# A change to a kernel

A Trainium2 kernel in Tile for eight cores. Each change is traced through the code before it is run; then its result is given, and at the end why.

## The inputs

From the reference program:

~~~python
D_MODEL = 1024
BATCH = 1
SEQ = 512
DEPTH = 2
GRID_W = 64
CTX_LEN = 256
D_MIX = D_MODEL
N_GROUPS_MIX = 4
GROUP_W = D_MIX // N_GROUPS_MIX
D_FF = 4 * D_MODEL
NORM_EPS = 1e-6
GN_EPS = 1e-5
CONV_K = 31
CONV_NORM_GROUPS = 4
RW_HEAD = 64
RW_HEADS = GROUP_W // RW_HEAD
RW_DECAY_LORA = 64
RW_A_LORA = 64
RW_GATE_LORA = 128
RW_LNX_EPS = 64e-5
POOL_WINDOWS = (2, 4, 8, 16)
POOL_CH = GROUP_W // len(POOL_WINDOWS)
MLA_HEADS = 4
MLA_NOPE = 64
MLA_ROPE = 32
MLA_V = 64
MLA_Q_RANK = 256
MLA_KV_RANK = 128
ROPE_BASE = 10000.0
Q_BLOCK = 128
N_CONV_IN = 2 * GROUP_W
N_POOL_IN = GROUP_W
N_Q_IN = MLA_Q_RANK
N_RW_IN = 3 * GROUP_W + RW_GATE_LORA + 2 * RW_DECAY_LORA + 2 * RW_A_LORA
N_KV_IN = MLA_KV_RANK + MLA_ROPE
OFF_POOL = N_CONV_IN
OFF_Q = OFF_POOL + N_POOL_IN
OFF_RW = OFF_Q + N_Q_IN
OFF_KV = OFF_RW + N_RW_IN
P_IN = OFF_KV + N_KV_IN
RW_R = 0
RW_K = GROUP_W
RW_V = 2 * GROUP_W
RW_G = 3 * GROUP_W
RW_W = RW_G + RW_GATE_LORA
RW_A = RW_W + 2 * RW_DECAY_LORA
~~~

The reference program's inputs, by name, type and shape, before any split over the cores:

~~~text
x: bfloat16 [1, 512, 1024]
c: bfloat16 [1, 1024]
ctx: bfloat16 [1, 256, 1024]
c_ctx: bfloat16 [1024]
ada_w: bfloat16 [2, 1024, 6144]
ada_b: bfloat16 [2, 6144]
norm1_g: bfloat16 [2, 1024]
norm2_g: bfloat16 [2, 1024]
w_in: bfloat16 [2, 1024, 2336]
w_out: bfloat16 [2, 1024, 1024]
conv_dw: bfloat16 [2, 31, 256]
conv_db: bfloat16 [2, 256]
conv_gn_g: bfloat16 [2, 256]
conv_gn_b: bfloat16 [2, 256]
conv_pw: bfloat16 [2, 256, 256]
pool_w: bfloat16 [2, 4, 64, 64]
pool_scale: bfloat16 [2, 256]
rw_mu_prev: bfloat16 [2, 1152]
rw_mu_next: bfloat16 [2, 1152]
rw_w0: bfloat16 [2, 2, 256]
rw_w2: bfloat16 [2, 2, 64, 256]
rw_a0: bfloat16 [2, 2, 256]
rw_a2: bfloat16 [2, 2, 64, 256]
rw_g2: bfloat16 [2, 128, 256]
rw_kk: bfloat16 [2, 256]
rw_ka: bfloat16 [2, 256]
rw_rk: bfloat16 [2, 4, 64]
rw_lnx_g: bfloat16 [2, 256]
rw_lnx_b: bfloat16 [2, 256]
mla_qn_g: bfloat16 [2, 256]
mla_wuq: bfloat16 [2, 256, 384]
mla_kvn_g: bfloat16 [2, 128]
mla_wukv: bfloat16 [2, 128, 512]
mlp_w1: bfloat16 [2, 1024, 4096]
mlp_w2: bfloat16 [2, 4096, 1024]
final_g: bfloat16 [1024]
~~~

## The kernel

This version passes the check below. Parts that the changes do not touch are left out, as marked.

~~~python
import contextlib
import numpy as np
import ml_dtypes
import concourse.bass as bass
from concourse import mybir
F = mybir.ActivationFunctionType
A = mybir.AluOpType
AX = mybir.AxisListType
BF = mybir.dt.bfloat16
F32 = mybir.dt.float32
G8 = [list(range(8))]
ALL8 = ("core_a", "core_b", "hbm")
HD = ("core_a", "core_b")
CDEC = 0.5 * float(np.exp(-0.5))
def input_shard_spec():
    return {
        "x": (None, ALL8, None),
        "ctx": (None, ALL8, None),
        "ada_w": (None, None, ALL8),
        "ada_b": (None, ALL8),
        "mlp_w1": (None, None, ALL8),
        "mlp_w2": (None, ALL8, None),
# ... lines 23 to 65 left out
def bc(ap, axis, n):
    a = ap.unsqueeze(axis)
    shp = list(a.shape)
    shp[axis] = n
    return a.broadcast_to(shp)
def kernel(tc, ins, outs):
    nc = tc.nc
    V, S, P, T, DQ = nc.vector, nc.scalar, nc.gpsimd, nc.tensor, nc.sync
# ... lines 74 to 79 left out
    QS = [slice(0, 64), slice(64, 128)]
    MAN = {mybir.EngineType.PE, mybir.EngineType.DVE, mybir.EngineType.Activation, mybir.EngineType.Pool}
    MAN2 = {mybir.EngineType.PE, mybir.EngineType.DVE, mybir.EngineType.Activation}
    SYNC = mybir.DependencyInfo(mybir.DependencyClass.Sync, mybir.DependencyReason.DATA)
    hd64 = (pid // 2) * 64
    d64 = (pid % 2) * 64
    with tc.sbuf_pool(name="sb", bufs=1) as sb, tc.psum_pool(name="pA", bufs=4) as pA, \
            tc.psum_pool(name="pB", bufs=2) as pB, tc.psum_pool(name="pC", bufs=2) as pC:
        def st(name, shape, dt=BF, tag=None):
            return sb.tile(list(shape), dt, name=name, tag=tag or name)
        def pa(dt=F32):
            return pA.tile([128, 512 if dt == F32 else 1024], dt, tag="a", name="psa")
        def pb(dt=F32):
            return pB.tile([128, 512 if dt == F32 else 1024], dt, tag="b", name="psb")
        def pc(dt=F32):
            return pC.tile([128, 512 if dt == F32 else 1024], dt, tag="c", name="psc")
        def mm(out, lhsT, rhs, start=True, stop=True):
            return T.matmul(out, lhsT, rhs, start=start, stop=stop, skip_group_check=True)
        def tr(out, in_, ident):
            return T.transpose(out, in_, ident)
        def act(out, in_, f, **k):
            return S.activation(out, in_, f, **k)
        def tt(out, a, b, op, eng=None):
            return (eng or V).tensor_tensor(out=out, in0=a, in1=b, op=op)
        def ts(out, a, s1, s2, op0, op1=A.bypass, eng=None):
            return (eng or V).tensor_scalar(out, a, s1, s2, op0, op1)
        def stt(out, a, s, b, op0, op1):
            return V.scalar_tensor_tensor(out=out, in0=a, scalar=s, in1=b, op0=op0, op1=op1)
        def exchange(pairs):
            with tc.collective(replica_groups=G8, shared_outs=[o for o, _, _ in pairs], sems=1) as cc:
                (recv,) = cc.sems
                inc = 0
                for o, i, k in pairs:
                    inc += cc.remote_dma_broadcast_einops(o, i, remote_sem=recv, **k)
                cc.wait_inc(recv, inc, acquire=[o for o, _, _ in pairs])
        cin = st("cin", [16, 128])
        DQ.dma_start(out=cin[0:8, :], in_=ins["c"][0].rearrange("(k p) -> k p", p=128))
        S.dma_start(out=cin[8:16, :], in_=ins["c_ctx"][:].rearrange("(k p) -> k p", p=128))
        ident = st("ident", [128, 128])
        S.dma_start(out=ident[:], in_=id_d[:, :])
        r128 = lambda ap: ap.rearrange("l (k p) -> k l p", p=128)
        RA = st("prowA", [32, 2, 128])
# ... lines 122 to 125 left out
        S.dma_start(out=RA[16:22], in_=r128(ins["ada_b"]))
        S.dma_start(out=RA[0:8], in_=r128(ins["norm1_g"]))
        S.dma_start(out=RA[8:16], in_=r128(ins["norm2_g"]))
# ... lines 129 to 133 left out
        P.dma_start(out=cb[:], in_=cb_d[bass.ds(pid, 1)].rearrange("a p f -> (a p) f"))
        cf = st("cf", [128, 259], F32)
        P.dma_start(out=cf[:], in_=cf_d[bass.ds(pid, 1)].rearrange("a p f -> (a p) f"))
        TRI = cb[:, 0:128]
# ... lines 138 to 142 left out
        dsel = cf[:, 0:2]
# ... lines 144 to 149 left out
        ones_c = st("ones_c", [128, 1])
# ... lines 151 to 166 left out
        def load_params():
            R = st("prow", [85, 2, 128])
# ... lines 169 to 197 left out
        def load_in(l, dep=None, part=0):
            if part != 2:
                W = {}
# ... lines 201 to 203 left out
            else:
                W = W0
# ... lines 206 to 213 left out
        def later(dep, out, in_):
            d = DQ.dma_start(out=out, in_=in_)
            if dep is not None:
                tc.add_manual_dep(d.ins, dep.ins.name, SYNC, reason="weights behind the exchange")
# ... lines 218 to 227 left out
        SW = {}
# ... lines 229 to 235 left out
        SEG = ((0, 0, 64), (1, 64, 96))
        def load_poolw():
            for g in range(4):
                o = 64 * (g % 2)
                DQ.dma_start(out=SW["poolw"][o:o + 64, :, g // 2, o:o + 64], in_=ins["pool_w"][:, g].rearrange("l p c -> p l c"))
        def conv_diags(l, eng):
            cvd = st("cvd", [128, 62, 64])
            for j in range(0, 62, 16):
                n = min(16, 62 - j)
                tt(cvd[:, j:j + n, :], bc(I2, 1, n), bc(pars[:, l, j:j + n], 2, 64), A.mult, eng=eng)
            return cvd
        def load_cp(l, W):
            wi = ins["w_in"][l].rearrange("(k p) c -> p k c", p=128)
            W["cp"] = st("w_cp", [128, 8, 768], tag="big2")
            for k in range(0, 8, 4):
                DQ.dma_start(out=W["cp"][:, k:k + 4, :], in_=wi[:, k:k + 4, 0:768])
        def load_mix(l, W, dep):
            W["wukv"] = st("wukv", [128, 512])
            later(dep, W["wukv"][:], ins["mla_wukv"][l])
            W["wuq"] = st("wuq", [128, 2, 384])
            later(dep, W["wuq"][:], ins["mla_wuq"][l].rearrange("(k p) c -> p k c", p=128))
            W["g2"] = st("g2", [128, 256])
            later(dep, W["g2"][:], ins["rw_g2"][l])
            W["pw"] = st("pw", [128, 2, 256])
            later(dep, W["pw"][:], ins["conv_pw"][l].rearrange("(k p) c -> p k c", p=128))
        def load_out(l, W, dep):
            W["out"] = st("w_out", [128, 8, 1024])
            wo = ins["w_out"][l].rearrange("(k p) c -> p k c", p=128)
            for k in range(0, 8, 2):
                later(dep, W["out"][:, k:k + 2, :], wo[:, k:k + 2, :])
        def load_mlp(l, W, dep):
            W["w1"] = st("w1", [128, 8, 512])
            w1 = ins["mlp_w1"][l].rearrange("(k p) c -> p k c", p=128)
            W["w2"] = st("w2", [128, 4, 1024])
            w2 = ins["mlp_w2"][l].rearrange("(k p) c -> p k c", p=128)
            for k in range(2):
                later(dep, W["w1"][:, 4 * k:4 * k + 4, :], w1[:, 4 * k:4 * k + 4, :])
            for k in range(2):
                later(dep, W["w2"][:, 2 * k:2 * k + 2, :], w2[:, 2 * k:2 * k + 2, :])
        mines = {}
        def ada(l):
            if l == 0:
                aw = aw0
            else:
                aw = aw1["t"]
            p = pb()
            for m in range(6):
                if m == 4:
                    yield
                for k in range(8):
                    mm(p[:, 4 * m:4 * m + 4], aw[:, k, 128 * m:128 * m + 128], svec[:, :, k], start=(k == 0), stop=(k == 7))
            mine = st("mod_mine", [128, 6, 2], F32)
# ... lines 288 to 299 left out
        def gap():
            if gaps:
                gaps.pop(0)()
        def rms_rep(n, pool=pa, a=0):
            sq = st("sq", [128, 8, 96])
            act(sq[:, :, 0:n], x[:, :, a:a + n], F.Square)
            p = pool()
            for k in range(8):
                mm(p[0:n, 0:1], sq[:, k, 0:n], ones_c[:], start=(k == 0), stop=(k == 7))
# ... lines 309 to 319 left out
        def norm_mod(dst, pieces, gmi, m6, jb, n, done, lo=None, split=False):
            engs = {0: V, 1: P}
            xg = st("xg", [128, 8, 96], F32, tag="YB")
            def pre(segs):
                for s, a, b in segs:
                    tt(xg[:, :, a:b], x[:, :, a:b], bc(gmi[:, :, s], 2, b - a), A.mult, eng=engs[s])
            if not split:
                pre([sg for sg in SEG if sg[1] < n])
                R = rms_rep(n)
            for i, pc in enumerate(pieces):
                if split:
                    pre(pc)
                    a0 = pc[0][1]
                    R = rms_rep(pc[0][2] - a0, pa, a0)
# ... lines 334 to 343 left out
            return last
        def resid(po, m0, nm, a0, pc, m6, jg, rt, eng=None):
            for s, a, b in pc:
                t = rt[:, m0:m0 + nm, a:b]
                tt(t, po[:, :, a - a0:b - a0], bc(m6[:, jg, m0:m0 + nm, s], 2, b - a), A.mult)
            for s, a, b in pc:
                xs = x[:, m0:m0 + nm, a:b]
                last = tt(xs, xs, rt[:, m0:m0 + nm, a:b], A.add, eng=eng)
            return last
        def layer(l, W, m6, gm, hooks):
            NT = 96 if l == 0 else 64
            HT = NT // 2
# ... lines 356 to 358 left out
            NB = 3 if l == 0 else 2
            dgs = [st(f"dgs{g}", [128, 3, 64]) for g in range(3)]
            def mk_dgs(g):
                c0 = st(f"c0_{g}", [128, 1], F32)
                tt(c0[:], muc(g, 0), muc(g, 1), A.add)
                ts(c0[:], c0[:], -1.0, 1.0, A.mult, A.add)
                for s, col in ((0, muc(g, 0)), (1, c0[:]), (2, muc(g, 1))):
                    if g == 2:
                        ts(dgs[g][:, s, :], I2, col, hmask, A.mult, A.mult)
                    else:
                        ts(dgs[g][:, s, :], I2, col, None, A.mult)
# ... lines 370 to 377 left out
            def fm(ps, j, w):
                for k in range(8):
                    wk = w(k)
                    if len(wk.shape) == 2:
                        mm(ps[:, 96 * j:96 * j + 96], wk, h[:, k, :], start=(k == 0), stop=(k == 7))
                    else:
                        for a in range(2):
                            mm(ps[64 * a:64 * a + 64, 96 * j:96 * j + 96], wk[:, a], h[:, k, :], start=(k == 0), stop=(k == 7))
# ... lines 386 to 423 left out
            tt(rs2[:], ssv[:], mhalf[0:96, 0:2], A.pow, eng=P)
            def rope(dst, src, nh, n, tmpname, eng=V):
                t1 = st(tmpname + "a", [96, nh, 32], F32)
                t2 = st(tmpname + "b", [96, nh, 32], F32)
                tt(t1[0:n], src, bc(cosT[0:n], 1, nh), A.mult, eng=eng)
                for a in range(2):
                    for j in range(2):
                        o, q_ = 16 * a + 8 * j, 16 * a + 8 * (1 - j)
                        tt(t2[0:n, :, o:o + 8], src[:, :, q_:q_ + 8], bc(sinT[0:n, o:o + 8], 1, nh), A.mult, eng=eng)
                tt(dst, t1[0:n], t2[0:n], A.add, eng=eng)
            def stack(dst, src, lo_at, eng=V):
                hi = [j for j in range(3) if j != lo_at]
                for j in hi:
                    eng.tensor_copy(dst[:, :, j, :], src)
                tt(dst[:, :, lo_at, :], src, dst[:, :, hi[0], :], A.subtract, eng=eng)
            kv = {}
            def kv_thread():
                krf = st("krf", [96, 1, 32], F32)
                rope(krf[:], pq[0:96, 384:416].unsqueeze(1), 1, 96, "kr")
                kst = st("kst", [96, 1, 3, 32])
                stack(kst[:], krf[:], 2)
                yield
                qkn = st("qkn", [96, 384], F32)
                ts(qkn[:, 0:256], pq[0:96, 0:256], rs2[:, 0:1], None, A.mult)
                ts(qkn[:, 256:384], pq[0:96, 256:384], rs2[:, 1:2], None, A.mult)
                pt = pb()
                for i in range(3):
                    tr(pt[:, 96 * i:96 * i + 96], qkn[:, 128 * i:128 * i + 128], identf[0:96, 0:96])
                QN = st("QN", [128, 3, 2, 96])
                yield
                qg = st("qg", [128, 3, 96], F32, tag="s2")
                tt(qg[:], pt[:, 0:288].rearrange("p (i t) -> p i t", t=96), bc(par[:, 70:73], 2, 96), A.mult)
                S.copy(QN[:, :, 0, :], qg[:])
                tt(QN[:, :, 1, :], qg[:], QN[:, :, 0, :], A.subtract, eng=P)
                yield
                pt = pb(BF)
                tr(pt[0:96, 0:96], kst[:, 0].rearrange("p a c -> p (a c)"), ident[0:96, 0:96])
                tr(pt[0:96, 128:256], QN[:, 2, 0, :], ident[:])
                krm = st("krm", [96, 96])
                S.copy(krm[:], pt[0:96, 0:96])
                ctm = st("ctm", [96, 128])
                S.copy(ctm[:], pt[0:96, 128:256])
                yield
                ckv = st("ckv", [128, 8, 2, 96])
                ckt = st("ckt", [96, 8, 128])
                krT = st("krT", [96, 8, 96])
                exchange([(ckv[:], QN[:, 2], dict(repeat="R p a t -> S p R a t")),
                          (krT[:], krm[:], dict(repeat="R p t -> S p R t")),
                          (ckt[:], ctm[:], dict(repeat="R p t -> S p R t"))])
                kv["t"] = QN, ckv, ckt, krT
            def own_thread():
                tcg = st("tcg", [128, 192], F32)
                act(tcg[:], p3_[:, 192:384], F.Tanh, scale=0.5)
                stt(own[:, 0:2, :].rearrange("p a t -> p (a t)"), tcg[:], 1.0, p3_[:, 0:192], A.add, A.mult)
                yield
                p4_ = pc()
                for a in range(2):
                    fm(p4_, a, lambda k: W["cp"][:, k, 512 + 128 * a:640 + 128 * a])
                fm(p4_, 2, lambda k: wr[:, k, 768:896])
                S.copy(own[:, 2:5, :].rearrange("p a t -> p (a t)"), p4_[:, 0:288])
                exchange([(Eall[:, 1:9], own[:], dict(repeat="R p f t -> S p R f t"))])
# ... lines 485 to 505 left out
            def pool_thread():
                def nslot(s, a):
                    return Eall[:, bass.ds(pid + s, 1), :, a:a + 15].rearrange("p o f t -> p (o f) t")
                P.tensor_copy(u5[:, :, 0, 15:62], own[:, :, 0:47])
                P.tensor_copy(u5[:, :, 1, 0:47], own[:, :, 17:64])
                P.tensor_copy(u5[:, :, 0, 0:15], nslot(0, 49))
                P.tensor_copy(u5[:, :, 1, 47:62], nslot(2, 0))
                if NB == 3:
                    P.tensor_copy(u5[:, :, 2, 15:47], own[:, :, 64:96])
                    P.tensor_copy(u5[:, :, 2, 0:15], nslot(0, 81))
                    P.tensor_copy(u5[:, :, 2, 47:62], nslot(2, 64))
                yield
                s2 = st("s2", [128, 2, 3, 62], F32)
                s4 = st("s4", [128, 2, 3, 62], F32, tag="sq")
                s8 = st("s8", [128, 3, 62], F32, tag="s8")
                win = st("win", [128, 2, 3, 32], F32)
                for a in range(2):
                    tt(s2[:, a, 0:NB, 1:62], up[:, a, 0:NB, 0:61], up[:, a, 0:NB, 1:62], A.add, eng=P)
                    tt(s4[:, a, 0:NB, 2:61], s2[:, a, 0:NB, 1:60], s2[:, a, 0:NB, 3:62], A.add, eng=P)
                tt(s8[:, 0:NB, 4:59], s4[:, 1, 0:NB, 2:57], s4[:, 1, 0:NB, 6:61], A.add, eng=P)
                P.tensor_copy(win[0:64, 0, 0:NB], s2[0:64, 0, 0:NB, 15:47])
                P.tensor_copy(win[64:128, 0, 0:NB], s4[64:128, 0, 0:NB, 15:47])
                P.tensor_copy(win[0:64, 1, 0:NB], s8[0:64, 0:NB, 15:47])
                tt(win[64:128, 1, 0:NB], s8[64:128, 0:NB, 11:43], s8[64:128, 0:NB, 19:51], A.add, eng=P)
                yield
                dl = st("dl", [128, 2, 3, 32])
                ypl = st("ypl", [128, 2, 96])
                for a in range(2):
                    iv = invc[:, a, 0:NT].rearrange("p (b t) -> p b t", t=32)
                    tt(win[:, a, 0:NB], win[:, a, 0:NB], iv, A.mult, eng=P)
                    tt(dl[:, a, 0:NB], win[:, a, 0:NB], up[:, a, 0:NB, 15:47], A.subtract, eng=P)
                yield
                pp = pa()
                for a in range(2):
                    mm(pp[:, 96 * a:96 * a + NT], W["poolw"][:, a, :], dl[:, a, 0:NB].rearrange("p b t -> p (b t)"))
                for a in range(2):
                    act(ypl[:, a, 0:NT], pp[:, 96 * a:96 * a + NT], F.Copy, scale=par[:, 68 + a:69 + a])
                yd["ypl"] = ypl
                yield
                cg = st("cg", [128, 1], F32)
                tt(cg[:], muc(3, 0), muc(3, 1), A.add)
                ts(cg[:], cg[:], -1.0, 1.0, A.mult, A.add)
                zg = st("zg", [128, 3, 32], F32)
                ts(zg[:, 0:NB], pgs[:, 0:NB, 15:47], cg[:], None, A.mult)
                stt(zg[:, 0:NB], pgs[:, 0:NB, 14:46], muc(3, 0), zg[:, 0:NB], A.mult, A.add)
                stt(zg[:, 0:NB], pgs[:, 0:NB, 16:48], muc(3, 1), zg[:, 0:NB], A.mult, A.add)
                tg = st("tg", [128, 96], F32)
                act(tg[:, 0:NT], zg[:, 0:NB].rearrange("p b t -> p (b t)"), F.Tanh, scale=0.5)
                yield
                sgt = st("sgt", [128, 96])
                ts(sgt[:, 0:NT], tg[:, 0:NT], 0.5, 0.5, A.mult, A.add)
                yield
                pgt = pa()
                for a in range(2):
                    mm(pgt[:, 96 * a:96 * a + NT], W["g2"][:, 128 * a:128 * a + 128], sgt[:, 0:NT])
                gate = st("gate", [128, 2, 96])
                S.copy(gate[:, :, 0:NT], pgt[:, 0:192].rearrange("p (h t) -> p h t", t=96)[:, :, 0:NT])
                yd["gate"] = gate
            def conv_thread():
                cv = st("cv", [128, 2, 96])
                pcv = pc()
                for a in range(2):
                    for j in range(31):
                        for q in QS:
                            mm(pcv[q, 96 * a:96 * a + NT], hooks["cvd"][q, 2 * j + a, :], uc[q, a, 0:NB, j:j + 32], start=(j == 0), stop=(j == 30))
                        if j % 6 == 5:
                            yield
                for a in range(2):
                    act(cv[:, a, 0:NT], pcv[:, 96 * a:96 * a + NT], F.Identity, scale=0.5, bias=par[:, 62 + a:63 + a])
                yd["cv"] = True
                yield
                pt = pa(BF)
                for a in range(2):
                    tr(pt[0:NT, 128 * a:128 * a + 128], cv[:, a, 0:NT], ident[:])
                yield
                xh = yield from groupnorm(pt[0:NT, 0:256], 1e-5, "cg_")
                yield
                pt2 = pa(BF)
                for a in range(2):
                    tr(pt2[:, 96 * a:96 * a + NT], xh[0:NT, 128 * a:128 * a + 128], ident[0:NT, 0:NT])
                gh = st("gh", [128, 4], F32)
                ts(gh[:], par[:, 64:68], 0.5, None, A.mult)
                yield
                zc = st("zc", [128, 2, 96], F32)
                tcv = st("tcv", [128, 2, 96], F32)
                scv = st("scv", [128, 2, 96])
                for a in range(2):
                    o = pt2[:, 96 * a:96 * a + NT]
                    act(zc[:, a, 0:NT], o, F.Identity, scale=gh[:, a:a + 1], bias=gh[:, 2 + a:3 + a])
                    act(tcv[:, a, 0:NT], o, F.Tanh, scale=gh[:, a:a + 1], bias=gh[:, 2 + a:3 + a])
                    stt(scv[:, a, 0:NT], tcv[:, a, 0:NT], 1.0, zc[:, a, 0:NT], A.add, A.mult)
                yield
                ycv = st("ycv", [128, 2, 96])
                for m in range(2):
                    pcv = pa()
                    for a in range(2):
                        mm(pcv[:, 0:NT], W["pw"][:, a, 128 * m:128 * m + 128], scv[:, a, 0:NT], start=(a == 0), stop=(a == 1))
                    S.copy(ycv[:, m, 0:NT], pcv[:, 0:NT])
                yd["ycv"] = ycv
            def att_thread():
# ... lines 606 to 615 left out
                def hilo(dst, ps, direct=False):
                    if direct:
                        S.copy(dst[0], ps)
                        tt(dst[1], ps, dst[0], A.subtract)
                        return
                    f = st("hlf", [128, 2, 96], F32, tag="tcg")
                    S.copy(f[:, :, 0:NT], ps)
                    S.copy(dst[0], f[:, :, 0:NT])
                    tt(dst[1], f[:, :, 0:NT], dst[0], A.subtract, eng=P)
                yield
                pqn = pb()
                for hh in range(4):
                    o = 64 * (hh % 2)
                    n_ = 0
                    for k in range(2):
                        for a in range(2):
                            mm(pqn[o:o + 64, 96 * (hh // 2):96 * (hh // 2) + NT], wq4[:, k, hh, 0:64], QN[:, k, a, 0:NT], start=(n_ == 0), stop=(n_ == 3))
                            n_ += 1
                qn2 = st("qn2", [128, 2, 2, 96])
                hilo((qn2[:, 0, :, 0:NT], qn2[:, 1, :, 0:NT]), pqn[:, 0:192].rearrange("p (a t) -> p a t", t=96)[:, :, 0:NT], True)
                yield
                qab = st("qab", [128, 2, 4, 96])
                for e in range(2):
                    if e:
                        yield
                    pqa = pb()
                    q = slice(64 * e, 64 * e + 64)
                    for hp in range(2):
                        for a in range(2):
                            mm(pqa[:, 96 * hp:96 * hp + NT], wukT[q, hp, :], qn2[q, a, hp, 0:NT], start=(a == 0), stop=(a == 1))
                    qd = qab[:].rearrange("p a (hp e) t -> p a hp e t", e=2)
                    hilo((qd[:, 0, :, e, 0:NT], qd[:, 1, :, e, 0:NT]), pqa[:, 0:192].rearrange("p (a t) -> p a t", t=96)[:, :, 0:NT])
                yield
                pqr = pb()
                n_ = 0
                for k in range(2):
                    for a in range(2):
                        mm(pqr[0:NT, 0:128], QN[:, k, a, 0:NT], wq4[:, k, :, 64:96], start=(n_ == 0), stop=(n_ == 3))
                        n_ += 1
                qrf = st("qrf", [96, 4, 32], F32)
                qrs = st("qrs", [96, 4, 32], F32, tag="sq")
                S.copy(qrs[0:NT], pqr[0:NT, 0:128].rearrange("p (h c) -> p h c", h=4))
                rope(qrf[0:NT], qrs[0:NT], 4, NT, "qr", P)
                qst = st("qst", [96, 4, 3, 32])
                stack(qst[0:NT], qrf[0:NT], 1, P)
                yield
                pt = pb(BF)
                for hh in range(4):
                    tr(pt[0:96, 96 * hh:96 * hh + NT], qst[0:NT, hh].rearrange("p a c -> p (a c)"), ident[0:NT, 0:NT])
                qrT = st("qrT", [96, 4, 96])
                V.tensor_copy(qrT[:, :, 0:NT], pt[0:96, 0:384].rearrange("p (h t) -> p h t", t=96)[:, :, 0:NT])
                PT = st("PT", [96, 8, 384], tag="hid")
                def score(dst, n_, hh, t0, t1, r0, r1, k0, k1):
                    a, b = ((qab[:, 0, hh, t0:t1], ckv[:, r0:r1, 0, k0:k1]), (qab[:, 1, hh, t0:t1], ckv[:, r0:r1, 0, k0:k1]),
                            (qab[:, 0, hh, t0:t1], ckv[:, r0:r1, 1, k0:k1]), (qrT[:, hh, t0:t1], krT[:, r0:r1, k0:k1]))[n_]
                    return mm(dst, a, b, start=(n_ == 0), stop=(n_ == 3))
                def softmax(parts, name, pr):
                    mx = st("mx" + name, [128, 3], F32)
# ... lines 674 to 677 left out
                    if len(parts) == 2:
                        tt(mx[:, 0:1], mx[:, 0:1], mx[:, 1:2], A.max)
                    ts(mx[:, 2:3], mx[:, 0:1], -sc, None, A.mult)
                    for i, (ps, d) in enumerate(parts):
                        act(d, ps.rearrange("p (r t) -> p r t", r=d.shape[1]), F.Exp, scale=sc, bias=mx[:, 2:3], accum_out=sm[:, i:i + 1])
                        yield
                    if len(parts) == 2:
                        tt(sm[:, 0:1], sm[:, 0:1], sm[:, 1:2], A.add)
                    V.reciprocal(sm[:, 2:3], sm[:, 0:1])
                    return sm[:, 2:3]
                def flip(pr, o, pool):
                    pt = pool(BF)
                    for r in range(8):
                        tr(pt[0:96, 128 * r:128 * r + 128], pr[:, r, :], ident[:])
                    V.tensor_copy(PT[:, :, o:o + 128], pt[0:96, :].rearrange("p (r t) -> p r t", r=8))
                yat = st("yat", [128, 2, 96])
                ol = st("ol", [128, 384])
                yt = st("yt", [128, 3, 64])
                yd["yat"] = yat
                def out_rows(pool, c, n, inv, put):
                    pol = pool()
                    for r in range(8):
                        mm(pol[:, 0:128], ckt[:, r, :], PT[:, r, 128 * c:128 * c + 128], start=(r == 0), stop=(r == 7))
                    S.copy(ol[:, 128 * c:128 * c + 128], pol[:, 0:128])
                    yield
                    po = pool()
                    for i in range(128 // n):
                        mm(po[n * i:n * i + n, 0:64], ol[:, 128 * c + n * i:128 * c + n * i + n], wkv4[:, i if n == 32 else 2 * c + i, 1, :])
                    act(yt[:, c, :], po[:, 0:64], F.Copy, scale=inv)
                    yield
                    put(pool(BF))
                def pair(hp, sp, pool):
                    s1, s2 = sp(), sp()
                    for s_, r_ in ((s1, 0), (s2, 4)):
                        for n_ in range(4):
                            for e in range(2):
                                score(s_[64 * e:64 * e + 64, 0:384], n_, 2 * hp + e, 0, 64, r_, r_ + 4, 0, 96)
                            if n_ % 2:
                                yield
                    pr = sb.tile([128, 8, 96], BF, name="pr", tag="pr", bufs=2)
                    inv = yield from softmax([(s1[:, 0:384], pr[:, 0:4, :]), (s2[:, 0:384], pr[:, 4:8, :])], f"l{hp}", pr)
                    flip(pr, 128 * hp, pool)
                    yield
                    def put(pt):
                        for e in range(2):
                            q = slice(64 * e, 64 * e + 64)
                            tr(pt[q, 0:64], yt[q, hp, :], ident[q, q])
                        S.copy(yat[:, hp, 0:64], pt[:, 0:64])
                    yield from out_rows(pool, hp, 64, inv, put)
                def context(pool):
                    s1 = pool()
                    for n_ in range(4):
                        for hh in range(4):
                            score(s1[32 * hh:32 * hh + 32, 0:256], n_, hh, 64, 96, 0, 8, 64, 96)
                    yield
                    prc = sb.tile([128, 8, 96], BF, name="pr", tag="pr", bufs=2)
                    P.memset(prc[:], 0.0)
                    inv = yield from softmax([(s1[:, 0:256], prc[:, :, 64:96])], "c", prc)
                    flip(prc, 256, pool)
                    yield
                    def put(pt):
                        tr(pt[0:64, 0:128], yt[:, 2, :], ident[:])
                        for e in range(2):
                            S.copy(yat[64 * e:64 * e + 64, :, 64:96], pt[0:64, 0:128].rearrange("p (h e t) -> p h e t", e=2, t=32)[:, :, e, :])
                    yield from out_rows(pool, 2, 32, inv, put)
                threads["h0"] = pair(0, pb, pb)
                threads["h1"] = pair(1, pc, pc)
                if l == 0:
                    threads["hc"] = context(pb)
            def runs(r, g, o, n):
                if o + 128 * n <= 771:
                    return pb3[r, g, o:o + 128 * n].rearrange("q (i u) -> q i u", u=128)[:, :, 0:64]
                return pb3[r, g, o - 64:o - 64 + 128 * n].rearrange("q (i u) -> q i u", u=128)[:, :, 64:128]
            def shift2(g):
                z = [pa(), pa()]
                for i0, n, o in ((0, 2, 0), (2, 4, 257)):
                    for t in range(3):
                        for p in range(2):
                            for r in range(2):
                                mm(z[r][QS[p], 64 * i0:64 * i0 + 64 * n], dgs[g][QS[r], t, :], runs(QS[r], g, o + 64 * p + t, n), start=(t == 0), stop=(t == 2))
                return z
            lo = slice(64, 128)
            DM, DC = 0, 0
            wsrc = hooks["wsrc"]
            SVf = st("SVf", [128, 12, 64])
            SVb = st("SVb", [128, 12, 64])
            BV = st("BV", [128, 12, 64])
            v = lambda t: t[lo, 0:384].rearrange("p (i t) -> p i t", t=64)
            par2 = lambda t, p: t[lo].rearrange("v (i p) t -> v i p t", p=2)[:, :, p, :]
            v3 = lambda t: t[:].rearrange("p (i t) -> p i t", t=64)
            p3 = lambda t: t[:, 0:384].rearrange("p (i t) -> p i t", t=64)
            rkb = st("rkb", [128, 64])
            ts(rkb[:], hdc(3).broadcast_to([128, 64]), 1.0, None, A.mult)
            a0h = st("a0h", [128, 1], F32)
            ts(a0h[:], hdc(2), 0.5, None, A.mult)
            hka = st("hka", [128, 2], F32)
            ts(hka[:, 0:1], hdc(1), -1.0, 1.0, A.mult, A.add)
            def value_thread():
                for p in range(2):
                    pv_ = pc()
                    for i in range(6):
                        c = 2 * i + p
                        o = (0 if c < 4 else 1) + 64 * c
                        for t in range(3):
                            mm(pv_[lo, 64 * i:64 * i + 64], pb3[:, 2, o + t:o + t + 64], dgs[2][:, t, :], start=(t == 0), stop=(t == 2))
                    S.copy(par2(SVf, p), v(pv_))
                    yield
                S.copy(SVb[lo], SVf[lo])
                for p in range(2):
                    pe = pc()
                    for i in range(6):
                        mm(pe[0:64, i:i + 1], lw[QS[p], i, :], ones_c[QS[p], :])
                    act(EC[:, :, p], pe[0:64, 0:6], F.Exp)
                ECv = EC[:].rearrange("v i p -> v (i p)")
                ts(ECf[:], ECv, dsel[0:64, 0:1], None, A.mult)
                ts(ECb[:], ECv, dsel[0:64, 1:2], None, A.mult)
                yield
                for p in range(2):
                    pk = pc()
                    for i in range(6):
                        mm(pk[lo, 64 * i:64 * i + 64], BK[QS[p], i, 1, :], Rt[QS[p], i, :])
                    tt(par2(base, p)[:, :, 0:64], v(pk), bc(mINC[lo], 1, 6), A.mult)
                    yield
                    pbn = pc()
                    for i in range(6):
                        mm(pbn[lo, 64 * i:64 * i + 64], rkd[QS[p], 64 * i:64 * i + 64], rkb[QS[p], :])
                    tt(par2(BV, p), v(pbn), par2(SVf, p), A.mult)
                    yield
                    pk = pc()
                    for i in range(6):
                        mm(pk[lo, 64 * i:64 * i + 64], BK[QS[p], i, 1, :], I2[QS[p], :])
                    S.copy(par2(base, p)[:, :, 64:128], v(pk))
                    S.copy(base[0:64].rearrange("v (i p) t -> v i p t", p=2)[:, :, p, 0:64], Rt[QS[p]])
                    yield
                for c0 in (0, 6):
                    pbv = pc()
                    for c in range(c0, c0 + 6):
                        mm(pbv[0:64, 64 * (c - c0):64 * (c - c0) + 64], BV[lo, c, :], I2[lo, :])
                    S.copy(YB[:, 1, c0:c0 + 6, :].rearrange("p c t -> p (c t)"), pbv[0:64, 0:384])
                    yield
            EC = st("EC", [64, 6, 2], F32)
            ECf = st("ECf", [64, 12], F32)
            ECb = st("ECb", [64, 12], F32)
            YB = st("YB", [64, 2, 12, 64])
            threads = dict(kv=kv_thread(), own=own_thread(), pool=pool_thread(), conv=conv_thread(), att=att_thread(), val=value_thread())
            if hooks["mixed"]:
                threads["ada"] = hooks["mixed"]()
            def fill(nm, n=1):
                if nm not in threads:
                    return
                for _ in range(n):
                    if next(threads[nm], 0) == 0:
                        return
            fill("kv", 2)
            fill("own")
            zw, za = shift2(0)
            fill("kv")
            th = st("th", [128, 384])
            act(th[:], zw[:, 0:384], F.Tanh)
            zal = st("zal", [128, 384])
            V.tensor_copy(zal[:], za[:, 0:384])
            zr, zk = shift2(1)
            zks = st("zks", [128, 384])
            S.copy(zks[:], zk[:, 0:384])
            fill("kv")
            pw_ = pa()
            mm(pw_[:, 0:384], ones_r[:], bc(W["w0"], 1, 6), start=True, stop=False)
            for i in range(6):
# ... lines 846 to 896 left out
            AR = st("AR", [128, 6, 2, 64])
            BK = st("BK", [128, 6, 2, 64])
# ... lines 899 to 902 left out
            fill("own")
            def warm(ps, n):
                for _ in range(n):
                    mm(ps[:, 0:512], ident[:], wsrc[:, 0:512])
            def mmp(d, lhsT, rhs, i0=0, n=6):
                ps = pa()
                w = rhs(0, QS[0]).shape[-1]
                warm(ps, d)
                for i in range(i0, i0 + n):
                    for q in QS:
                        first = mm(ps[q, w * (i - i0):w * (i - i0) + w], lhsT(i, q), rhs(i, q))
                if d < 0:
                    hooks["gathered"](first)
                return ps[:, 0:w * n].rearrange("p (i t) -> p i t", t=w)
            sel = lambda t: (lambda i, q: t[q, i, :])
            flat2 = lambda t: (lambda i, q: t[q, i].rearrange("p a t -> p (a t)"))
            Q = st("Q0", [128, 6, 64])
            U = st("U0", [128, 6, 64])
            Uo = st("Uo", [128, 6, 64])
            AA = st("AA", [128, 6, 128])
            Z = st("Z0", [128, 6, 128])
# ... lines 924 to 945 left out
            def ev(name, ps, eng, add=None):
                t = st(name, [128, 6, 64], tag=dict(N1="U0", NT1="Q0", N2="U2", NT2="Q2", NT4="U4", M2="tha", M3="kkr").get(name, name))
                if add is not None:
                    tt(t[:], ps, add[:], A.add)
                elif eng is S:
                    S.copy(t[:], ps)
                else:
                    V.tensor_copy(t[:], ps)
                return t
            def zstep(lhsT, Zi, name, neg=False):
                Zn = st(name, [128, 6, 128], tag=dict(Z2="Z0").get(name, name))
                for hh in range(2):
                    sl = slice(3 * hh, 3 * hh + 3)
                    pz = mmp(DM if hh == 0 else 0, sel(lhsT), sel(Zi), 3 * hh, 3)
                    if neg:
                        stt(Zn[:, sl, :], Zi[:, sl, :], -1.0, pz, A.mult, A.subtract)
                    else:
                        tt(Zn[:, sl, :], pz, Zi[:, sl, :], A.add)
                return Zn
# ... lines 965 to 982 left out
            N, NT_ = ev("N1", pn, S), ev("NT1", pnt, V)
# ... lines 984 to 998 left out
            Z = zstep(NT4, Z3, "Z2", neg=True)
            fill("val", 2)
            fill("conv")
            Wt = st("Wt", [128, 12, 128])
            Wv = Wt[:].rearrange("q (g i p) t -> q g i p t", p=2, g=2)
            pwg = []
            for g in range(2):
                pws = [pb(), pb()] if g else [pa(), pa()]
                for ii in range(3):
                    for p in range(2):
                        mm(pws[p][:, 128 * ii:128 * ii + 128], ident[:], base[:, 6 * g + 2 * ii + p, :], start=(ii == 0), stop=False)
                pwg.append(pws)
            for g in range(2):
                pws = pwg[g]
                for ii in range(3):
                    for p in range(2):
                        mm(pws[p][:, 128 * ii:128 * ii + 128], AA[QS[p], 3 * g + ii, :], Z[QS[p], 3 * g + ii, :], start=False, stop=True)
                V.tensor_copy(Wv[:, g, :, 0, :], pws[0][:, 0:384].rearrange("q (i t) -> q i t", t=128))
                S.copy(Wv[:, g, :, 1, :], pws[1][:, 0:384].rearrange("q (i t) -> q i t", t=128))
            P.memset(SVf[0:64, 0, :], 0.0)
            P.memset(SVb[0:64, 3, :], 0.0)
            of = list(range(12))
            ob = [3, 2, 1, 0] + list(range(11, 3, -1))
            pys = [pa(), pa()]
            begun = set()
            FILL = [("val", "conv"), ("val", "att"), ("h0", "ada"), ("h0",), ("h0",), ("h0", "pool"), ("h0", "conv"), ("h0", "conv", "pool"), ("h0", "conv"), ("h0", "conv", "pool"), ("h0", "conv", "conv")]
            def y_part(c, lhsT, rhs):
                b = c // 6
                mm(pys[b][0:64, 64 * (c % 6):64 * (c % 6) + 64], lhsT, rhs, start=(b not in begun), stop=True)
                begun.add(b)
            for n in range(12):
                cf_, cb_ = of[n], ob[n]
                if n < 11:
                    pf, pbk = pa(), pa()
                    warm(pf, DC)
                    mm(pf[0:64, 0:64], Wt[:, cf_, 64:128], SVf[:, cf_, :])
                    ts(SVf[0:64, of[n + 1], :], pf[0:64, 0:64], ECf[:, cf_:cf_ + 1], None, A.mult)
                    mm(pbk[0:64, 0:64], Wt[:, cb_, 64:128], SVb[:, cb_, :])
                    act(SVb[0:64, ob[n + 1], :], pbk[0:64, 0:64], F.Copy, scale=ECb[:, cb_:cb_ + 1])
                y_part(cf_, SVf[:, cf_, :], Wt[:, cf_, 0:64])
                y_part(cb_, SVb[0:64, cb_, :], Wt[0:64, cb_, 0:64])
                if n < 11:
                    for nm in FILL[n]:
                        fill(nm)
            S.copy(YB[:, 0, 0:6, :].rearrange("p c t -> p (c t)"), pys[0][0:64, 0:384])
            V.tensor_copy(YB[:, 0, 6:12, :].rearrange("p c t -> p (c t)"), pys[1][0:64, 0:384])
            def rwkv_out_thread():
                yrp = pa()
                for hh in range(4):
                    for d in range(2):
# ... lines 1049 to 1051 left out
                yield
                pbs = pa()
                for hh in range(4):
                    for d in range(2):
                        mm(pbs[64 * (hh % 2):64 * (hh % 2) + 64, 96 * (hh // 2):96 * (hh // 2) + NT], I2[0:64, :], YR[:, 2 * hh + d, 1, 0:NT], start=(d == 0), stop=(d == 1))
                yield
                pt = pa(BF)
                for a in range(2):
                    tr(pt[:, 96 * a:96 * a + NT], xhr[0:NT, 128 * a:128 * a + 128], ident[0:NT, 0:NT])
                yield
                yrw = st("yrw", [128, 2, 96])
                yrt = st("yrt", [128, 2, 96], F32)
                for a in range(2):
                    act(yrt[:, a, 0:NT], pt[:, 96 * a:96 * a + NT], F.Identity, scale=par[:, 73 + a:74 + a], bias=par[:, 75 + a:76 + a])
                    tt(yrt[:, a, 0:NT], yrt[:, a, 0:NT], pbs[:, 96 * a:96 * a + NT], A.add)
                tt(yrw[:, :, 0:NT], yrt[:, :, 0:NT], yd["gate"][:, :, 0:NT], A.mult)
                yd["yrw"] = yrw
            YR = st("YR", [64, 8, 2, 96])
# ... lines 1070 to 1076 left out
            def out_part(po, m0, parts, first):
                for m in range(m0, m0 + mper):
                    for k, src in parts:
                        mm(po[:, NT * (m - m0):NT * (m - m0) + NT], W["out"][:, k, 128 * m:128 * m + 128], src[:, k % 2, 0:NT],
                           start=(first and m == m0 and k == 0), stop=(k == 3))
            def out_thread():
                for nm in ("pool", "conv"):
                    fill(nm, 40)
                for i in range(8 // mper):
                    pos.append(pb())
                for i in range(8 // mper):
                    out_part(pos[i], mper * i, [(k, yd[("ycv", "", "ypl")[k // 2]]) for k in (0, 1, 4, 5)], True)
# ... lines 1089 to 1096 left out
            ORDER = """h1 h1 conv* hc h1 pool h1 pool conv h1 hc conv h1 h1 hc pool rwo conv h0 h1 rwo h0 hc conv h1 rwo conv hc h0 rwo h1 conv rwo hc
# ... lines 1098 to 1113 left out
            PCS = [[(1, 64, 96)], [(0, 0, 64)]] if l == 0 else [[(0, 0, 32)], [(0, 32, 64)]]
            OFF = [pc[0][1] for pc in PCS]
            HTS = [pc[0][2] - pc[0][1] for pc in PCS]
# ... lines 1117 to 1119 left out
            def h2at(a, b):
                c = OFF.index(a)
                return h2[c][:, :, 0:b - a]
            with tc.collective(replica_groups=G8, shared_outs=blk, sems=2) as cc:
                def send(c):
                    cc.remote_dma_broadcast_einops(blk[c], h2[c][:], remote_sem=cc.sems[c], repeat="R p k t -> S p R k t")
# ... lines 1126 to 1130 left out
            for c in range(2):
                NC = 8 * HTS[c]
                for m in range(4):
# ... lines 1134 to 1138 left out
                    rl = sb.tile([128, 512], BF, name="rl", tag="pr", bufs=2)
# ... lines 1140 to 1143 left out
            with tc.collective(replica_groups=G8, shared_outs=blk, sems=2) as cc:
                for c in (1, 0):
                    NC = 8 * HTS[c]
# ... lines 1147 to 1160 left out
            for c in (1, 0):
                NC = 8 * HTS[c]
# ... lines 1163 to 1166 left out
        def finish_ada(g):
            while True:
                try:
                    next(g)
                except StopIteration as e:
                    return e.value
# ... lines 1173 to 1195 left out
        for nm in ("w2d", "a2d", "w0", "poolw"):
# ... lines 1197 to 1200 left out
        def start0(mk):
            def one():
                V.memset(SW["poolw"][:], 0.0)
                V.tensor_copy(base[0:64, :, 64:128], bc(I2[0:64], 1, 12))
                next(lp)
            def two():
                next(lp)
                mk(0)
            gaps.extend((one, two))
        def normed0(inst, mk):
            mk(1)
            mk(2)
            next(lp)
            ms0.__exit__(None, None, None)
            load_poolw()
            with tc.issue_after(inst.ins):
                hk0["cvd"] = conv_diags(0, V)
        def normed1(inst, mk):
            for g in range(3):
                mk(g)
        def gathered0(inst):
            load_out(0, W0, inst)
            aw1["t"] = st("ada_w", [128, 8, 768], tag="big2")
            src = ins["ada_w"][1].rearrange("(k p) c -> p k c", p=128)
            for m in range(3):
                later(inst, aw1["t"][:, :, 256 * m:256 * m + 256], src[:, :, 256 * m:256 * m + 256])
            load_mlp(0, W0, inst)
        def turned0(inst):
            nx["W"] = load_in(1, inst)
            for nm in ("w2d", "a2d", "w0", "poolw"):
                nx["W"][nm] = SW[nm][:, 1]
        def mixed0():
            nx["ada"] = ada(1)
            next(nx["ada"])
            next(nx["ada"])
            yield
        def gathered2_0(inst):
            load_mix(1, nx["W"], inst)
            load_out(1, nx["W"], inst)
        def normed2_0(inst):
            with tc.issue_after(inst.ins):
                hk1["cvd"] = conv_diags(1, V)
# ... lines 1243 to 1251 left out
        R = rms_rep(64)
# ... lines 1253 to 1257 left out
        pt = pa(BF)
# ... lines 1259 to 1266 left out
~~~

## The check

Each version is built for the chip and then run in the instruction-level simulator with its race detector on. The run must end, and the outputs must be finite and agree with the reference within bounds. A version can fail by a data race, a semaphore race, a deadlock, NaN or inf, wrong values, a read of memory that it has not written, or a refusal by the build. The simulator fills memory that was never written with NaN and refuses most reads of bytes that still belong to an earlier tile. Tile gives a tile its slot at its first write; tiles of one tag take their slots in the order in which the code first writes them, while other ready work may be reordered; a deadlock over slots is found when the kernel is built.

## Change 1, to the kernel above

~~~diff
--- before.py
+++ after.py
@@ -278,7 +278,7 @@
                 aw = aw0
             else:
                 aw = aw1["t"]
-            p = pb()
+            p = pc() if l else pb()
             for m in range(6):
                 if m == 4:
                     yield
@@ -535,7 +535,7 @@
                     tt(win[:, a, 0:NB], win[:, a, 0:NB], iv, A.mult, eng=P)
                     tt(dl[:, a, 0:NB], win[:, a, 0:NB], up[:, a, 0:NB, 15:47], A.subtract, eng=P)
                 yield
-                pp = pa()
+                pp = pc()
                 for a in range(2):
                     mm(pp[:, 96 * a:96 * a + NT], W["poolw"][:, a, :], dl[:, a, 0:NB].rearrange("p b t -> p (b t)"))
                 for a in range(2):
@@ -555,7 +555,7 @@
                 sgt = st("sgt", [128, 96])
                 ts(sgt[:, 0:NT], tg[:, 0:NT], 0.5, 0.5, A.mult, A.add)
                 yield
-                pgt = pa()
+                pgt = pc()
                 for a in range(2):
                     mm(pgt[:, 96 * a:96 * a + NT], W["g2"][:, 128 * a:128 * a + 128], sgt[:, 0:NT])
                 gate = st("gate", [128, 2, 96])
@@ -645,25 +645,7 @@
                             mm(pqa[:, 96 * hp:96 * hp + NT], wukT[q, hp, :], qn2[q, a, hp, 0:NT], start=(a == 0), stop=(a == 1))
                     qd = qab[:].rearrange("p a (hp e) t -> p a hp e t", e=2)
                     hilo((qd[:, 0, :, e, 0:NT], qd[:, 1, :, e, 0:NT]), pqa[:, 0:192].rearrange("p (a t) -> p a t", t=96)[:, :, 0:NT])
-                yield
-                pqr = pb()
-                n_ = 0
-                for k in range(2):
-                    for a in range(2):
-                        mm(pqr[0:NT, 0:128], QN[:, k, a, 0:NT], wq4[:, k, :, 64:96], start=(n_ == 0), stop=(n_ == 3))
-                        n_ += 1
-                qrf = st("qrf", [96, 4, 32], F32)
-                qrs = st("qrs", [96, 4, 32], F32, tag="sq")
-                S.copy(qrs[0:NT], pqr[0:NT, 0:128].rearrange("p (h c) -> p h c", h=4))
-                rope(qrf[0:NT], qrs[0:NT], 4, NT, "qr", P)
-                qst = st("qst", [96, 4, 3, 32])
-                stack(qst[0:NT], qrf[0:NT], 1, P)
-                yield
-                pt = pb(BF)
-                for hh in range(4):
-                    tr(pt[0:96, 96 * hh:96 * hh + NT], qst[0:NT, hh].rearrange("p a c -> p (a c)"), ident[0:NT, 0:NT])
                 qrT = st("qrT", [96, 4, 96])
-                V.tensor_copy(qrT[:, :, 0:NT], pt[0:96, 0:384].rearrange("p (h t) -> p h t", t=96)[:, :, 0:NT])
                 PT = st("PT", [96, 8, 384], tag="hid")
                 def score(dst, n_, hh, t0, t1, r0, r1, k0, k1):
                     a, b = ((qab[:, 0, hh, t0:t1], ckv[:, r0:r1, 0, k0:k1]), (qab[:, 1, hh, t0:t1], ckv[:, r0:r1, 0, k0:k1]),
@@ -741,9 +723,27 @@
                             S.copy(yat[64 * e:64 * e + 64, :, 64:96], pt[0:64, 0:128].rearrange("p (h e t) -> p h e t", e=2, t=32)[:, :, e, :])
                     yield from out_rows(pool, 2, 32, inv, put)
                 threads["h0"] = pair(0, pb, pb)
-                threads["h1"] = pair(1, pc, pc)
+                threads["h1"] = pair(1, pa, pc)
                 if l == 0:
                     threads["hc"] = context(pb)
+                yield
+                pqr = pb()
+                n_ = 0
+                for k in range(2):
+                    for a in range(2):
+                        mm(pqr[0:NT, 0:128], QN[:, k, a, 0:NT], wq4[:, k, :, 64:96], start=(n_ == 0), stop=(n_ == 3))
+                        n_ += 1
+                qrf = st("qrf", [96, 4, 32], F32)
+                qrs = st("qrs", [96, 4, 32], F32, tag="sq")
+                S.copy(qrs[0:NT], pqr[0:NT, 0:128].rearrange("p (h c) -> p h c", h=4))
+                rope(qrf[0:NT], qrs[0:NT], 4, NT, "qr", P)
+                qst = st("qst", [96, 4, 3, 32])
+                stack(qst[0:NT], qrf[0:NT], 1, P)
+                yield
+                pt = pb(BF)
+                for hh in range(4):
+                    tr(pt[0:96, 96 * hh:96 * hh + NT], qst[0:NT, hh].rearrange("p a c -> p (a c)"), ident[0:NT, 0:NT])
+                V.tensor_copy(qrT[:, :, 0:NT], pt[0:96, 0:384].rearrange("p (h t) -> p h t", t=96)[:, :, 0:NT])
             def runs(r, g, o, n):
                 if o + 128 * n <= 771:
                     return pb3[r, g, o:o + 128 * n].rearrange("q (i u) -> q i u", u=128)[:, :, 0:64]
@@ -786,11 +786,11 @@
                 for p in range(2):
                     pe = pc()
                     for i in range(6):
-                        mm(pe[0:64, i:i + 1], lw[QS[p], i, :], ones_c[QS[p], :])
-                    act(EC[:, :, p], pe[0:64, 0:6], F.Exp)
-                ECv = EC[:].rearrange("v i p -> v (i p)")
-                ts(ECf[:], ECv, dsel[0:64, 0:1], None, A.mult)
-                ts(ECb[:], ECv, dsel[0:64, 1:2], None, A.mult)
+                        mm(pe[lo, i:i + 1], lw[QS[p], i, :], ones_c[QS[p], :])
+                    act(EC[lo, :, p], pe[lo, 0:6], F.Exp)
+                ECv = EC[lo].rearrange("v i p -> v (i p)")
+                ts(ECf[lo], ECv, dsel[lo, 0:1], None, A.mult)
+                ts(ECb[lo], ECv, dsel[lo, 1:2], None, A.mult)
                 yield
                 for p in range(2):
                     pk = pc()
@@ -815,9 +815,9 @@
                         mm(pbv[0:64, 64 * (c - c0):64 * (c - c0) + 64], BV[lo, c, :], I2[lo, :])
                     S.copy(YB[:, 1, c0:c0 + 6, :].rearrange("p c t -> p (c t)"), pbv[0:64, 0:384])
                     yield
-            EC = st("EC", [64, 6, 2], F32)
-            ECf = st("ECf", [64, 12], F32)
-            ECb = st("ECb", [64, 12], F32)
+            EC = st("EC", [128, 6, 2], F32)
+            ECf = st("ECf", [128, 12], F32)
+            ECb = st("ECb", [128, 12], F32)
             YB = st("YB", [64, 2, 12, 64])
             threads = dict(kv=kv_thread(), own=own_thread(), pool=pool_thread(), conv=conv_thread(), att=att_thread(), val=value_thread())
             if hooks["mixed"]:
@@ -1021,7 +1021,7 @@
             ob = [3, 2, 1, 0] + list(range(11, 3, -1))
             pys = [pa(), pa()]
             begun = set()
-            FILL = [("val", "conv"), ("val", "att"), ("h0", "ada"), ("h0",), ("h0",), ("h0", "pool"), ("h0", "conv"), ("h0", "conv", "pool"), ("h0", "conv"), ("h0", "conv", "pool"), ("h0", "conv", "conv")]
+            FILL = """val att|val conv att|h0 ada|h0 conv|h0 conv|h0 h1 pool|h1 conv|h1 h0 conv|h1 h0 pool conv|h0 conv|h0 pool""".split("|")
             def y_part(c, lhsT, rhs):
                 b = c // 6
                 mm(pys[b][0:64, 64 * (c % 6):64 * (c % 6) + 64], lhsT, rhs, start=(b not in begun), stop=True)
@@ -1029,16 +1029,18 @@
             for n in range(12):
                 cf_, cb_ = of[n], ob[n]
                 if n < 11:
-                    pf, pbk = pa(), pa()
-                    warm(pf, DC)
-                    mm(pf[0:64, 0:64], Wt[:, cf_, 64:128], SVf[:, cf_, :])
-                    ts(SVf[0:64, of[n + 1], :], pf[0:64, 0:64], ECf[:, cf_:cf_ + 1], None, A.mult)
-                    mm(pbk[0:64, 0:64], Wt[:, cb_, 64:128], SVb[:, cb_, :])
-                    act(SVb[0:64, ob[n + 1], :], pbk[0:64, 0:64], F.Copy, scale=ECb[:, cb_:cb_ + 1])
+                    o = 64 * (n % 2)
+                    pf, pbk = pys[0][lo, o:o + 64], pys[1][lo, o:o + 64]
+                    mm(pf, Wt[:, cf_, 64:128], SVf[:, cf_, :])
+                    ts(SVf[0:64, of[n + 1], :], pf, ECf[lo, cf_:cf_ + 1], None, A.mult)
+                    mm(pbk, Wt[:, cb_, 64:128], SVb[:, cb_, :])
+                    act(SVb[0:64, ob[n + 1], :], pbk, F.Copy, scale=ECb[lo, cb_:cb_ + 1])
+                if n == 11:
+                    fill("h0")
                 y_part(cf_, SVf[:, cf_, :], Wt[:, cf_, 0:64])
                 y_part(cb_, SVb[0:64, cb_, :], Wt[0:64, cb_, 0:64])
                 if n < 11:
-                    for nm in FILL[n]:
+                    for nm in FILL[n].split():
                         fill(nm)
             S.copy(YB[:, 0, 0:6, :].rearrange("p c t -> p (c t)"), pys[0][0:64, 0:384])
             V.tensor_copy(YB[:, 0, 6:12, :].rearrange("p c t -> p (c t)"), pys[1][0:64, 0:384])
@@ -1059,6 +1061,7 @@
                 for a in range(2):
                     tr(pt[:, 96 * a:96 * a + NT], xhr[0:NT, 128 * a:128 * a + 128], ident[0:NT, 0:NT])
                 yield
+                fill("pool", 40)
                 yrw = st("yrw", [128, 2, 96])
                 yrt = st("yrt", [128, 2, 96], F32)
                 for a in range(2):
~~~

### Trace

1. The hunks in order.
 - `ada`: the PSUM tile of layer 1's call moves from tag "b" (2 bufs) to tag "c" (2 bufs).
 - `pool_thread`: `pp` and `pgt` move from tag "a" (4 bufs) to "c".
 - `att_thread`: the `pqr`/`qrs`/`qst`/`qrT` block moves behind the registration of `h0`, `h1`, `hc`. `h1` becomes `pair(1, pa, pc)`, with scores in tag "a".
 - `value_thread`: `pe`, `EC`, `ECf`, `ECb` and `dsel` are used at partitions 64:128, and the three tiles are declared with 128 rows.
 - `FILL` is rewritten as a string.
 - Scan loop: `pf`/`pbk` become columns o:o+64 of rows 64:128 of `pys[0]`/`pys[1]`, `warm(pf, DC)` goes, and `fill("h0")` is added at n = 11.
 - `rwkv_out_thread`: `fill("pool", 40)` is added before `yd["gate"]` is read.

2. `ada` on tag "c". `mixed0` calls `next` twice in one fill, so both matmul parts (m 0..3, then 4..5) are traced together. The read of `p` is in left-out lines. At that point (n = 2) tag "c" holds conv's `pcv`, and the `val` tiles before it each drain into SBUF. Could `p` wait on a later "c" tile? Its inputs are `aw1["t"]` and `svec`. The weight DMA waits on the matmul given to `gathered0`, traced before the scan. No cycle shows.

3. Tag "c" over time. `pcv` is taken by the `fill("conv")` before `Wt`, and is freed after 10 inner yields (j = 5, 11, 17, 23, 29 for each a) plus the `act` pair. The other slot then serves `val`, `ada`, `pp`, `pgt` and the flips of `h1`. Does any of those need two "c" tiles at once? `flip` drains `pt` by `V.tensor_copy(PT...)`, `pol` drains to `ol`, `po` drains to `yt`, `pp` to `ypl`, `pgt` to `gate`. Each lives alone. `pcv` needs only `hooks["cvd"]` and `uc`, no further PSUM, so the tag always moves on.

4. Tag "a" in the scan. `pys` takes two slots at n = 0, when `pf` and `pbk` write them first, and keeps them until the `YB` copies. `h1` takes two with `s1, s2` at n = 5 and n = 7. Four slots, four tiles. Does another user come in the loop? Conv is filled once before, then at n = 1, 3, 4, 6, 7, 8, 9, which makes 8 steps. Its `pt = pa(BF)` stands behind step 11, so it is not reached. Pool no longer uses "a", and `val` uses "c". After the loop `ORDER` fills `h1` further, the two Exp reads that free `s1` and `s2` among its steps, and these need no new "a" tile. The `YB` copies free `pys`. `h1` then continues only on "c". No slot cycle.

5. Moved rope block. Is `qrT` written before `score` with n_ = 3 reads it? The printed yields of `att_thread` number five before and five after. The old `FILL` gave `att` one step in the loop (n = 1), the new one gives two (n = 0 and n = 1), and fills in left-out lines are unchanged. The old code had to have `h0` registered for its `h0` fill at n = 2, and registration was then the generator's last act. Thus the old generator was exhausted by n = 1 at the latest, and the new one by n = 0. The second call meets `next(threads[nm], 0) == 0` and returns. `h0` is first filled at n = 2 and `h1` at n = 5, both after the write.

6. Tags in that block. `qrs` shares "sq" with `s4`. Both are created and written in one step and read in the same step, so neither can hold the slot while waiting for the other. `PT`, `yat`, `ol` and `yt` are named earlier, but their slots come at their first writes in later steps. The "pr" tag has 2 bufs. `h0` has 9 fills by n = 11 (n = 2, 3, 4, 5, 7, 8, 9, 10, 11), so its flip is traced. `h1` stands at step 4, before its `pr` is created. No three live `pr` tiles arise here.

7. Shift to the upper half in `value_thread`. `mm(pe[lo, i:i+1], lw[QS[p], i, :], ones_c[QS[p], :])` has K = 64 and M = 64, output at partitions 64:128, which is column tile 64. Each p has its own `pe`, so row tiles do not share it. `act(EC[lo, :, p], pe[lo, 0:6])` fills all 12 columns over p = 0, 1 before the two `ts` read them. Rows 0:64 of the three tiles are never written. Are they read? The scan reads `ECf[lo, ...]` and `ECb[lo, ...]` only. Allocated bytes per partition are unchanged, since a 64-row tile already reserves all partitions.

8. `dsel[lo]`. `dsel = cf[:, 0:2]`, and `cf` is [128, 259], loaded whole by DMA, so the rows are written. Their values in rows 64:128 come from `host_tables`, which is left out. A per-core direction selector would be equal on all rows, but no printed line shows it. This remains an open point, not a finding.

9. PSUM bits in `pys`. The y groups write rows 0:64 and start once per bank (`b not in begun`). Bank 0 starts at n = 0. Bank 1 starts at n = 4, where `cb_` = 11. `pf` and `pbk` use the default `start=True` on rows 64:128 of the same banks. Does that clear the y bits? The Trainium skill's PSUM page states that a first matmul clears the bank only in the 32-partition quadrants that it writes, here quadrants 2 and 3. The y bits lie in quadrants 0 and 1. Likewise the y start at n = 4 leaves `pbk`'s data alone.

10. First, middle and last trips. n = 0: o = 0, `pf` = `pys[0][64:128, 0:64]`, result to `SVf[0:64, 1]`, while `pbk` feeds `SVb[0:64, 2]`. n = 1: o = 64. n = 5: o = 64, `cf_` = 5, `cb_` = 10. n = 10: o = 0, writing `SVf[0:64, 11]` and `SVb[0:64, 4]`. n = 11 has no `pf` and only the y parts. Column reuse after two trips puts a PE write behind the earlier Vector or Scalar read. That pair, and the PE y write against a Vector read in the same bank, are same-tensor accesses of two engines, for which Tile generates the waits. The final `YB` copies read rows 0:64 only.

11. Operand legality. `ts(SVf[0:64, ...], pf, ECf[lo, ...])` has one PSUM tensor input at partition 64, a scalar at partition 64, and output at partition 0. Input and scalar agree row by row. The output shift by two quadrants has a neighbour form in `S.copy(base[0:64]..., Rt[QS[p]])` at p = 1 for the Scalar queue. The Trainium skill's Vector page treats start quadrants that differ from those of earlier instructions as a matter of when an instruction is held, and has the hang begin with an instruction that has two SBUF tensor inputs, of which this instruction has none.

12. Removed `warm(pf, DC)`: DC = 0, so it issued nothing. `FILL[n].split()` yields name lists for n = 0..10, since the string has 11 fields. `val` keeps n = 0 and n = 1, so the second half of `YB[:, 1]` is still traced. Pool keeps three steps.

13. `fill("pool", 40)` inside the `rwo` generator advances a different generator, so there is no re-entry. It can only make `yd["gate"]` present earlier. Any PSUM tile that pool still had to take would be in "c", while `rwo` holds `pbs` in "a". The earlier "c" tiles are drained by reads written before that step, so here there is no mutual wait. The later `fill("pool", 40)` in `out_thread` finds it exhausted.

14. Weighing. The riskiest new access is the state product inside the y banks. The quadrant scope of the clear and the same-bank waits close it. Slot counts for "a" close exactly at four, and the "c" tiles drain one by one. The left-out values of `dsel` rows 64:128 and the hidden fills leave some doubt. The forecast is that the version passes.

Verdict before the run: it passes the check (chance of passing: 82 in 100).

### Result

The version passed the check.

## Why change 1 passed

A near version deadlocked:

~~~text
concourse.bass_interp.DeadlockException: Deadlock detected!
Tile psa_1649 (needed by I-1650, InstMatmult from kernel.py::97) is waiting for a slot of tag 'a' of pool 'pA' (bufs=4); all of that tag's slots are held by psa_1352, psa_1353, psa_1523, psa_1524.
If the tiles on a line above must be live at the same time, raise bufs= for their tag or give some of them another tag.
Core 0, ins I-1651, InstMatmult from kernel.py::97 deadlocked waiting for instruction I-1650, InstMatmult from kernel.py::97 to start in instruction I-1651
Core 0, ins I-1652, InstActivation from kernel.py::101 deadlocked waiting for instruction I-1651, InstMatmult from kernel.py::97 to complete in instruction I-1652
[cut]
~~~

From that version to this one:

~~~diff
--- before.py
+++ after.py
@@ -536,5 +536,5 @@
                     tt(dl[:, a, 0:NB], win[:, a, 0:NB], up[:, a, 0:NB, 15:47], A.subtract, eng=P)
                 yield
-                pp = pa()
+                pp = pc()
                 for a in range(2):
                     mm(pp[:, 96 * a:96 * a + NT], W["poolw"][:, a, :], dl[:, a, 0:NB].rearrange("p b t -> p (b t)"))
@@ -556,5 +556,5 @@
                 ts(sgt[:, 0:NT], tg[:, 0:NT], 0.5, 0.5, A.mult, A.add)
                 yield
-                pgt = pa()
+                pgt = pc()
                 for a in range(2):
                     mm(pgt[:, 96 * a:96 * a + NT], W["g2"][:, 128 * a:128 * a + 128], sgt[:, 0:NT])
~~~

The tightest place is PSUM tag "a", which has 4 slots. `pys = [pa(), pa()]` holds two from n = 0 until the `YB` copies after the scan. With `threads["h1"] = pair(1, pa, pc)`, the new `FILL` runs `h1` at n = 5, 6, 7 and 8. These trips trace only its four score steps, so `s1` and `s2` hold the other two slots. Their Exp reads come in later fills.

Any further "a" tile first written from n = 7, where `s2` is first written, until the `YB` copies has no slot. `pp = pc()` keeps pool out of it, and the printed conv fills stop short of `pt = pa(BF)`.

The near version differs only in those two lines. Its message names four holders: psa_1352 and psa_1353, likely `pys`, and psa_1523 and psa_1524, likely `s1` and `s2`. The waiting psa_1649 is likely `pp`, because I-1650 and I-1651 are matmuls and I-1652 is an activation from the `act` helper. `pgt` is followed by `S.copy` instead.

The slot rule comes from the message and the check's text. The older kernel also had `pp = pa()`. There `h1` scored in "c", and `pf`, `pbk` drained at once.

For the state products in the `pys` banks, the Trainium skill's PSUM page limits the clear to the quadrants written. Rows 64:128 therefore leave the y bits in rows 0:64 alone.

On a chip. No chip run of this version is shown, and a pass in the simulator leaves that open.

The trace in hindsight. The forecast was right, and step 4 decided it: four slots, four tiles, and "Pool no longer uses "a"".

Step 5 is false in "The old code had to have `h0` registered for its `h0` fill at n = 2". `fill` has `if nm not in threads: return`, so an early fill is skipped silently. "the new one by n = 0" therefore does not follow from that fill: it needs five earlier att fills. Those fills are in left-out lines.

Step 8 rested on the unseen `dsel` rows, and the pass settles that their values serve in the simulator. Step 12's claim about the second half of `YB[:, 1]` also rested on left-out fills. The near run implies that pool likely had a fill before the scan, since its three scan steps alone stop before `pp`.

To carry over. When long-lived score tiles move to a PSUM tag that accumulators already hold, count the slots over every interleaved thread up to the read that frees them, and check that each other user of that tag has moved or comes later.
